# A change to a kernel

A Trainium2 kernel in raw Bass. Each change is traced through the code before it is run; then its result is given, and at the end why.

## The inputs

From the reference program:

~~~python
D_MODEL = 1024
BATCH = 1
SEQ = 256
DEPTH = 2
PLE_DIM = 256
EPS = 1e-6
N_ATTN_HEADS = 8
N_BUCKETS = 32
MAX_DISTANCE = 128
SC_WIDTH = D_MODEL // 2
CONV_WIDTH = 3
SWA_HEADS = N_ATTN_HEADS
SWA_KV_HEADS = 2
SWA_HEAD_DIM = (D_MODEL // 2) // SWA_HEADS
SWA_WINDOW = 128
SWA_BLOCK = 128
SWA_Q_WIDTH = SWA_HEADS * SWA_HEAD_DIM
SWA_KV_WIDTH = SWA_KV_HEADS * SWA_HEAD_DIM
D_IN_EVEN = 3 * SC_WIDTH + SWA_Q_WIDTH + 2 * SWA_KV_WIDTH
MOBA_HEADS = N_ATTN_HEADS
MOBA_HEAD_DIM = D_MODEL // MOBA_HEADS
MOBA_BLOCK = 256
MOBA_TOPK = 3
MOBA_Q_CHUNK = 32
D_FF = ((8 * D_MODEL // 3 + 127) // 128) * 128
N_EXPERTS = 8
TOP_K = 2
D_FF_EXPERT = 7 * D_MODEL // 2
N_EVEN = (DEPTH + 1) // 2
N_ODD = DEPTH // 2
kernel_name = "hybrid_conv_swa_moba_moe_trunk"
_drawn_inputs = setup_inputs
def setup_inputs(seed: int = 0) -> dict:
    key = jax.random.key(seed)
    ks = iter(jax.random.split(key, 40))
    f32 = jnp.float32
    def dense(shape, fan_in):
        return jax.random.normal(next(ks), shape, f32) * (fan_in ** -0.5)
    def gain(shape):
        return 1.0 + 0.05 * jax.random.normal(next(ks), shape, f32)
    return {
        "x": jax.random.normal(next(ks), (BATCH, SEQ, D_MODEL), f32),
        "p": jax.random.normal(next(ks), (DEPTH, BATCH, SEQ, PLE_DIM), f32),
        "rel_bias": 0.5 * jax.random.normal(next(ks), (N_BUCKETS, N_ATTN_HEADS), f32),
        "final_norm": gain((D_MODEL,)),
        "e_norm_mix": gain((N_EVEN, D_MODEL)),
        "e_w_in": dense((N_EVEN, D_MODEL, D_IN_EVEN), D_MODEL),
        "e_conv_w": dense((N_EVEN, CONV_WIDTH, SC_WIDTH), CONV_WIDTH),
        "e_sinks": 0.5 * jax.random.normal(next(ks), (N_EVEN, SWA_HEADS), f32),
        "e_w_out": dense((N_EVEN, SC_WIDTH + SWA_Q_WIDTH, D_MODEL), SC_WIDTH + SWA_Q_WIDTH),
        "e_norm_ffn": gain((N_EVEN, D_MODEL)),
        "e_ffn_gate": dense((N_EVEN, D_MODEL, D_FF), D_MODEL),
        "e_ffn_up": dense((N_EVEN, D_MODEL, D_FF), D_MODEL),
        "e_ffn_down": dense((N_EVEN, D_FF, D_MODEL), D_FF),
        "e_norm_ple": gain((N_EVEN, D_MODEL)),
        "e_ple_gate": dense((N_EVEN, D_MODEL, D_MODEL), D_MODEL),
        "e_ple_proj": dense((N_EVEN, PLE_DIM, D_MODEL), PLE_DIM),
        "o_norm_mix": gain((N_ODD, D_MODEL)),
        "o_w_qkv": dense((N_ODD, D_MODEL, 3 * D_MODEL), D_MODEL),
        "o_w_o": dense((N_ODD, D_MODEL, D_MODEL), D_MODEL),
        "o_norm_ffn": gain((N_ODD, D_MODEL)),
        "o_router": dense((N_ODD, D_MODEL, N_EXPERTS), D_MODEL),
        "o_exp_gate": dense((N_ODD, N_EXPERTS, D_MODEL, D_FF_EXPERT), D_MODEL),
        "o_exp_up": dense((N_ODD, N_EXPERTS, D_MODEL, D_FF_EXPERT), D_MODEL),
        "o_exp_down": dense((N_ODD, N_EXPERTS, D_FF_EXPERT, D_MODEL), D_FF_EXPERT),
        "o_norm_ple": gain((N_ODD, D_MODEL)),
        "o_ple_gate": dense((N_ODD, D_MODEL, D_MODEL), D_MODEL),
        "o_ple_proj": dense((N_ODD, PLE_DIM, D_MODEL), PLE_DIM),
    }
def setup_inputs(seed=0):
    import zlib
    import numpy as np
    out = dict(_drawn_inputs(seed))
    spreads = {}
    factors = {'e_sinks': 4.742, 'o_norm_ple': 66.872, 'e_norm_ple': 3.262, 'o_norm_mix': 2.96}
    for name, (base, spread) in spreads.items():
        noise = np.random.default_rng([zlib.crc32(name.encode()), seed]).standard_normal(out[name].shape)
        drawn = base * np.exp(spread * noise) if base else spread * noise
        out[name] = jnp.asarray(drawn.astype(out[name].dtype))
    for name, factor in factors.items():
        out[name] = (out[name] * factor).astype(out[name].dtype)
    return out
~~~

## The kernel

This version passes the check below. Parts that the changes do not touch are left out, as marked.

~~~python
from contextlib import ExitStack
import numpy as np
import concourse.bass as bass
from concourse import mybir
F32 = mybir.dt.float32
F32R = mybir.dt.float32r
I32 = mybir.dt.int32
ALU = mybir.AluOpType
ACT = mybir.ActivationFunctionType
AX = mybir.AxisListType.X
P = 128
SEQ, D, HEADS, BUCKETS, PLE = 256, 1024, 8, 32, 256
TT = SEQ // P
KC = D // P
EPS = 1e-6
HALF = 512
MASKED = -1e30
DIAGS = 3 * P
SC = D // 2
SWA_D, SWA_KV, SWA_WINDOW = 64, 2, 128
MOBA_D = D // HEADS
D_FF = 2816
PAIRS = D_FF // (2 * P)
EXPERTS, TOP_K, D_FFE = 8, 2, 3584
BLOCKS = D_FFE // HALF
EXTRA = 3
JOBS = EXPERTS + EXTRA
TILE = 2048
RAW, SPLIT = 6, 3
Q0_T, KV_T, CONV_T = 0, 2, 3
OUT0_T = 9
FFN_T = 13
PLE0_T = FFN_T + 3 * PAIRS
QKV_T = PLE0_T + 5
OUT1_T = QKV_T + 3 * HEADS // 2
PROJ1_T = OUT1_T + 4
MOE_T = PROJ1_T + 1
JOB_TILES = 6 * BLOCKS
GATE1_T = MOE_T
assert JOB_TILES % RAW == 0 and RAW % SPLIT == 0
C_IDENT, C_TRI, C_IOTA, C_ONES = 0, P, 2 * P, 3 * P
C_BEFORE = 4 * P
C_EIDX = C_BEFORE + EXPERTS * EXPERTS
C_END = C_EIDX + EXPERTS
# ... lines 45 to 64 left out
def trunk(nc, x, p, rel_bias, final_norm, e_norm_mix, e_w_in, e_conv_w, e_sinks, e_w_out,
# ... lines 66 to 70 left out
    diag_dram = nc.dram_tensor("diag_scratch", (HEADS, 2 * DIAGS), F32, kind="Internal").ap()
    with ExitStack() as ctx:
        def sb(name, shape, dt=F32):
            return ctx.enter_context(nc.sbuf_tensor(name, shape, dt))
        def sem(name):
            return ctx.enter_context(nc.semaphore(name))
# ... lines 77 to 80 left out
        xn = sb("xn", [P, TT, D])
# ... lines 82 to 97 left out
        ssq = sb("ssq", [P, 4, TT])
# ... lines 99 to 120 left out
        sig = work[:, 2 * D:4 * D].rearrange("p (b n) -> p b n", b=4)
# ... lines 122 to 137 left out
        bank = [ctx.enter_context(nc.psum_tensor(f"bank{i}", [P, HALF], F32)) for i in range(8)]
        tile_loaded = [sem(f"tile_loaded{i}") for i in range(RAW)]
        hi_made, lo_made, tile_used = sem("hi_made"), sem("lo_made"), sem("tile_used")
        x_loaded, cst_loaded = [sem("x_loaded0"), sem("x_loaded1")], sem("cst_loaded")
# ... lines 142 to 151 left out
        h_ready, squares_made, xn_ready = sem("h_ready"), sem("squares_made"), sem("xn_ready")
# ... lines 153 to 162 left out
        gated_made = sem("gated_made")
        sig_made, proj_made = sem("sig_made"), sem("proj_made")
# ... lines 165 to 173 left out
        y_made, scatter_ready, scatter_added = sem("y_made"), sem("scatter_ready"), sem("scatter_added")
        out_stored = sem("out_stored")
        sum_ready = sem("sum_ready")
        block = ctx.enter_context(nc.Block())
        def last_job(eng):
            eng.wait_ge(jobs_ready, 1)
            return eng.value_load(job_int[0:1, 3:4], min_val=EXPERTS - 1, max_val=JOBS - 1)
        def each_job(eng, body):
            with eng.Fori(0, EXPERTS - 1) as j:
                body(j)
            last = last_job(eng)
            with eng.If(last > EXPERTS - 1):
                with eng.Fori(EXPERTS - 1, last) as j:
                    body(j)
            body(last, last=True)
            return last + 1
        def by_group(tile, regrouped):
            if regrouped:
                v = tile.rearrange("p (k j g d) -> p g k j d", k=4, j=4, g=SWA_KV)
            else:
                v = tile.rearrange("p (k g j d) -> p g k j d", k=4, g=SWA_KV, j=4)
            return [v[:, g] for g in range(SWA_KV)]
        def head_out(layer, hd, dst):
            if layer == 0:
                lanes = slice(SWA_D * (hd % 2), SWA_D * (hd % 2) + SWA_D)
                return dst[lanes, 4 + hd // 2, :], bank[7][lanes, 0:SEQ]
            return dst[:, hd, :], bank[7][:, 0:SEQ]
        def qkv_beside(hd):
            i = 3 * (hd // 2) + 3
            return [] if hd >= HEADS - 2 else [i + 2] if hd % 2 else [i, i + 1]
        QUARTERS = [(half, t) for half in range(2) for t in range(TT)]
        def norm_groups(i):
            first = 0 if i == 3 else 4
            return [(g, half, t, bank[first + g]) for g, (half, t) in enumerate(QUARTERS)]
        def wait_sum(eng, done, b, n):
            eng.wait_ge(*((tile_used, n + 1) if b == 3 else (sum_ready, 3 * done + b + 1)))
        @block.sync
        def _(sp):
            def load(n, src, slot=None):
                if slot is not None or n >= RAW:
                    sp.wait_ge(lo_made, n - RAW + 1)
                slot = n % RAW if slot is None else slot
                sp.dma_start(raw[:, slot].rearrange("p (c n) -> p c n", c=src.shape[1]), src)\
                  .then_inc(tile_loaded[slot], 16)
            def cols_of(w, c0, n, k0=0, k=KC):
                return w[k0 * P:(k0 + k) * P, c0:c0 + n].rearrange("(c p) n -> p c n", p=P)
            def rows_of(w, pair):
                return w[pair * 2 * P:(pair + 1) * 2 * P, :].rearrange("(c p) n -> p c n", p=P)
            for t in range(TT):
                sp.dma_start(h[:, t], x[0, t * P:(t + 1) * P, :]).then_inc(x_loaded[t], 16)
            w_in = e_w_in[0]
            for i in range(2):
                load(Q0_T + i, cols_of(w_in, 3 * SC, HALF, 4 * i, 4))
            load(KV_T, cols_of(w_in, 4 * SC, 2 * P))
            for i in range(2):
                for part, first in enumerate((SC, 2 * SC, 0)):
                    load(CONV_T + 3 * i + part, cols_of(w_in, first + i * 2 * P, 2 * P))
            for i in range(4):
                load(OUT0_T + i, rows_of(e_w_out[0], i))
# ... lines 233 to 255 left out
            def expert(j, e):
                base = MOE_T + JOB_TILES * j
                halves = tuple(enumerate(((eg, 0), (eg, 4), (eu, 0), (eu, 4))))
                for i, (w, k) in halves:
                    load(base + i, w[e, 0, :, k:k + 4], slot=(MOE_T + i) % RAW)
                with sp.Fori(1, BLOCKS) as b:
                    for i, (w, k) in halves:
                        load(base + 6 * b + (i - 2), w[e, b, :, k:k + 4], slot=(MOE_T + 4 + i) % RAW)
                    for i in range(2):
                        load(base + 6 * b + (i + 2), ed[e, 2 * b + (i - 2)], slot=(MOE_T + 8 + i) % RAW)
                for i in range(2):
                    load(base + (JOB_TILES - 2 + i), ed[e, 2 * BLOCKS - 2 + i], slot=(MOE_T + 4 + i) % RAW)
# ... lines 268 to 275 left out
            for q in range(4):
                t, cols = q // 2, slice(q % 2 * HALF, (q % 2 + 1) * HALF)
                sp.wait_ge(xn_ready, 4 * 6 + q + 1)
                sp.dma_start(out[0, t * P:(t + 1) * P, cols], xn[:, t, cols]).then_inc(out_stored, 16)
            sp.wait_ge(out_stored, 16 * 4)
        @block.gpsimd
        def _(pool):
            def load_gain(i):
                pool.dma_start(gain[:, i % 2], bass.AP(tensor=gains[i].tensor, offset=gains[i].offset, ap=[[0, P], [1, D]]))\
                    .then_inc(gain_loaded[i % 2], 16)
            def load_bias(layer):
                for col, n in ((0, 2 * P), (2 * P, P)):
                    pool.dma_start(bias[:, :, col:col + n],
                                   bass.AP(tensor=diag_dram.tensor, offset=layer * DIAGS,
                                           ap=[[1, P], [2 * DIAGS, HEADS], [1, n]])).then_inc(bias_loaded[layer], 16)
            pool.wait_ge(diag_copied, 2)
            pool.dma_start(diag_dram, diag).then_inc(diag_stored, 16)
            pool.wait_ge(diag_stored, 16)
            load_bias(0)
            pool.dma_start(sink[:, :], bass.AP(tensor=e_sinks.tensor, offset=0, ap=[[0, P], [1, HEADS]])).then_inc(aux_loaded, 16)
            pool.dma_start(taps, e_conv_w[0].rearrange("k (c q) -> (k c) q", q=P)).then_inc(aux_loaded, 16)
            pool.dma_start(p_raw[:, 0], p[0, 0].rearrange("(t q) n -> q t n", q=P)).then_inc(aux_loaded, 16)
            pool.dma_start(p_raw[:, 1], p[1, 0].rearrange("(t q) n -> q t n", q=P)).then_inc(aux_loaded, 16)
            pool.dma_start(r_raw[:, :, :], o_router[0].rearrange("(c q) e -> q c e", q=P)).then_inc(aux_loaded, 16)
            load_gain(1)
            pool.wait_ge(negmax_ready, HEADS)
            load_bias(1)
            for i in range(2, 7):
                pool.wait_ge(xn_ready, 4 * (i - 1))
                load_gain(i)
        @block.scalar
        def _(act):
# ... lines 308 to 312 left out
               .then_inc(first_gain_loaded, 16)
            def split(n, slot=None, rounds=None):
                slot = n % RAW if slot is None else slot
                rounds = n // RAW if rounds is None else rounds
                act.wait_ge(tile_loaded[slot], 16 * rounds + 16)
                act.activation(w_hi[:, slot % SPLIT], raw[:, slot], ACT.Copy).then_inc(hi_made, 1)
            def load_table(use, function):
                act.activation(table_probe[:, use:use + 1], cst[0:1, 0:1], function)
            def step(n, slot=None, rounds=None):
                act.wait_ge(tile_used, n + 1)
                split(n + SPLIT if slot is None else None, None if slot is None else (slot + SPLIT) % RAW, rounds)
            def norm(i, between):
                for t in range(TT):
                    for half in range(2):
                        act.wait_ge(*((h_ready, 4 * (i - 1) + 2 * t + half + 1) if i else (x_loaded[t], 16)))
                        at = slice(half * HALF, (half + 1) * HALF)
                        act.activation(xn[:, t, at], h[:, t, at], ACT.Square, scale=D ** -0.5,
                                       accum_out=ssq[:, half, t:t + 1]).then_inc(squares_made, 1)
                if i == 6:
                    return
                between()
                for g, half, t, b in norm_groups(i):
                    act.wait_ge(xT_ready, 4 * i + g + 1)
                    act.activation(x_hi[:, 4 * half:4 * half + 4, t * P:(t + 1) * P],
                                   b[:, :].rearrange("p (c t) -> p c t", c=4), ACT.Copy).then_inc(x_hi_made, 1)
            def attention(layer, lead, extra):
                first = layer * HEADS
                def exponentials(hd):
                    a = first + hd
                    s, st = score[:, a % 2], stat[:, a % 2]
                    act.wait_ge(negmax_ready, a + 1)
                    act.activation(s[:, 0:P], s[:, 0:P], ACT.Exp, bias=st[:, 1, 0:1], accum_out=st[:, 2, 0:1])
                    if layer == 0:
                        act.activation(st[:, 3, :], st[:, 1, :], ACT.Exp, bias=sink[:, hd:hd + 1])
                    act.activation(s[:, P:DIAGS], s[:, P:DIAGS], ACT.Exp, bias=st[:, 1, 1:2],
                                   accum_out=st[:, 2, 1:2]).then_inc(exp_made, 1)
                def output(hd):
                    act.wait_ge(oT_ready, first + hd + 1)
                    dst, src = head_out(layer, hd, m_hi)
                    act.activation(dst, src, ACT.Copy).then_inc(oT_hi_made, 1)
                exponentials(0)
                exponentials(1)
                lead()
                for hd in range(HEADS):
                    extra(hd)
                    if hd:
                        output(hd - 1)
                    act.wait_ge(probT_ready, first + hd + 1)
                    if hd == 0:
                        act.wait_ge(diag_stored, 16)
                    act.activation(probT[:, hd % 2], bank[6][:, 0:DIAGS], ACT.Copy).then_inc(probT_made, 1)
                    if hd + 2 < HEADS:
                        exponentials(hd + 2)
                output(HEADS - 1)
            def split_q(n):
                act.wait_ge(tile_loaded[n], 16)
                for dst, src in zip(by_group(w_hi[:, n], True), by_group(raw[:, n], False)):
                    ins = act.activation(dst, src, ACT.Copy)
                ins.then_inc(hi_made, 1)
# ... lines 372 to 374 left out
            step(Q0_T)
            act.wait_ge(tile_used, Q0_T + 2)
            for j in range(4):
                act.activation(q0T[:, j], bank[j][:, 0:SEQ], ACT.Copy).then_inc(q0_made, 1)
            split(Q0_T + 1 + SPLIT)
            act.wait_ge(tile_used, KV_T + 1)
            act.activation(k0T, bank[4][:, 0:SEQ], ACT.Copy).then_inc(kv0_made, 1)
            act.activation(v0, bank[5][:, 0:SEQ].rearrange("p (t n) -> p t n", t=TT), ACT.Copy).then_inc(kv0_made, 1)
# ... lines 383 to 389 left out
            def beside(hd):
                if hd < 4:
                    conv_tile(hd + 2)
                elif hd % 2:
                    step(OUT0_T + hd // 2 - 2)
            def conv_tile(n):
                act.wait_ge(tile_used, CONV_T + n + 1)
                i, part = n // 3, n % 3
                if part == 0:
                    if i:
                        act.wait_ge(conv_made, 1)
                    act.activation(c_sb, bank[(3 * i) % 4][:, :].rearrange("p (j t) -> p j t", j=2), ACT.Copy).then_inc(c_made, 1)
                if part == 2:
                    act.wait_ge(conv_made, i + 1)
                    act.activation(m_hi[:, 2 * i:2 * i + 2], conv_a, ACT.Copy).then_inc(conv_hi_made, 1)
                split(CONV_T + n + SPLIT)
# ... lines 406 to 410 left out
            def ffn_up(n, i, parity, slot, rounds):
                step(n, slot, rounds[0])
                if not isinstance(i, int):
                    act.wait_ge(hid_made, i)
                act.activation(silu, bank[0][:, :], ACT.Silu).then_inc(silu_made, 1)
                act.wait_ge(hid_made, i + 1)
                act.activation(hid_hi[parity], hid.rearrange("p (j t) -> p j t", j=2), ACT.Copy).then_inc(hid_hi_made, 1)
                step(n + 1, (slot + 1) % RAW, rounds[1])
            def rounds(n):
                return (n + SPLIT) // RAW
            ffn_up(FFN_T, 0, 0, FFN_T % RAW, (rounds(FFN_T), rounds(FFN_T + 1)))
            with act.Fori(0, (PAIRS - 1) // 2) as r:
                for u in range(2):
                    n = FFN_T + 2 + 3 * u
                    ffn_up(n + 6 * r, 1 + u + 2 * r, 1 - u, n % RAW, (rounds(n) + r, rounds(n + 1) + r))
                    step(n + 2 + 6 * r, (n + 2) % RAW, rounds(n + 2) + r)
            def sigmoids(done, n):
                for b in range(4):
                    wait_sum(act, done, b, n)
                    act.activation(sig[:, b], bank[4 + b][:, :], ACT.Sigmoid).then_inc(sig_made, 1)
            norm(2, lambda: step(PLE0_T - 1))
            for i in range(3):
                step(PLE0_T + i)
            load_table(1, ACT.Sigmoid)
            sigmoids(2, PLE0_T + 4)
            norm(3, lambda: step(PLE0_T + 3))
            load_table(2, ACT.Exp)
            split(PLE0_T + 4 + SPLIT)
            def qkv_tile(i):
                act.wait_ge(tile_used, QKV_T + i + 1)
                pair, part = i // 3, i % 3
                if part < 2:
                    dst, src = (q1T, k1T)[part][:, 2 * pair:2 * pair + 2], bank[i % 4][:, :].rearrange("p (j t) -> p j t", j=2)
                else:
                    dst, src = v1[:, :, pair * 2 * P:(pair + 1) * 2 * P], bank[i % 4][:, :].rearrange("p (t n) -> p t n", t=TT)
                act.activation(dst, src, ACT.Copy).then_inc(qkv1_made, 1)
                split(QKV_T + i + SPLIT)
            def beside1(hd):
                for i in qkv_beside(hd):
                    qkv_tile(i)
                if hd >= HEADS - 2:
                    step(OUT1_T + hd - HEADS + 2)
# ... lines 453 to 463 left out
            load_table(3, ACT.Silu)
            act.wait_ge(tile_used, PROJ1_T + 1)
            for b in range(4):
                act.activation(proj1[:, b], bank[b][:, :], ACT.Copy).then_inc(proj_made, 1)
            def gathered(j):
                for half in range(2):
                    act.wait_ge(gather_ready, 2 * j + (half + 1))
                    act.activation(x_hi[:, 4 * half:4 * half + 4, 0:P],
                                   bank[4 + half][:, :].rearrange("p (c t) -> p c t", c=4), ACT.Copy).then_inc(xg_hi_made, 1)
            def expert(j, last=False):
                done = JOB_TILES * j
                def st(k, b=None):
                    n = MOE_T + k
                    r = (n + SPLIT) // RAW + (JOB_TILES // RAW) * j
                    if b is None:
                        step(n + done, n % RAW, r)
                    else:
                        step(n + done + 6 * b, n % RAW, r + b)
                def silu_of():
                    act.activation(silu, bank[0][:, :], ACT.Silu).then_inc(e_silu_made, 1)
                def hidT_of(b):
                    act.wait_ge(hidT_ready, BLOCKS * j + b + 1)
                    act.activation(hidT_hi, bank[2][:, :].rearrange("p (c t) -> p c t", c=4), ACT.Copy).then_inc(hidT_hi_made, 1)
# ... lines 487 to 504 left out
                for half in range(2):
                    act.wait_ge(*((tile_used, done + (MOE_T + JOB_TILES)) if half else (y_ready, j + 1)))
                    act.activation(y_sb[:, half * HALF:(half + 1) * HALF], bank[6 + half][:, :], ACT.Copy).then_inc(y_made, 1)
                if not last:
                    st(JOB_TILES - 1)
# ... lines 510 to 518 left out
        PASSES = ((0, 1), (1, 0), (0, 0))
        @block.tensor
        def _(pe):
            def three(dst, stat_hl, mov_hl, start, stop, tick=None):
                for i, (a, b) in enumerate(PASSES):
                    mm = pe.matmul(dst, stat_hl[a], mov_hl[b], start=start and i == 0, stop=stop and i == 2)
                if tick is not None:
                    mm.then_inc(tick, 1)
            def w_tile(slot, n):
                return [w[:, slot % SPLIT].rearrange("p (c n) -> p c n", n=n) for w in (w_hi, w_lo)]
            def both(pair, *at):
                return [t[at] for t in pair]
            XHL, MHL = (x_hi, x_lo), (m_hi, m_lo)
            ALL = slice(None)
            def wait_tile(n):
                pe.wait_ge(lo_made, n + 1)
            def wait_chunks(norm, k):
                pe.wait_ge(x_lo_made, 4 * norm + 2 + 2 * (k // 4))
            def up_tile(n, b, slot=None, norm=None):
                wait_tile(n)
                w = w_tile(n if slot is None else slot, 2 * P)
                for f in range(2):
                    for k in range(KC):
                        if norm is not None and f == 0 and k in (0, 4):
                            wait_chunks(norm, k)
                        three(bank[b][:, f * SEQ:(f + 1) * SEQ], both(w, ALL, k, slice(f * P, (f + 1) * P)),
                              both(XHL, ALL, k), k == 0, k == KC - 1, tile_used if (f, k) == (1, KC - 1) else None)
            def token_tile(n, b, first, cols, tick):
                w = w_tile(n, 2 * P)
                for t in range(TT):
                    for k in range(KC):
                        three(bank[b][:, t * cols:(t + 1) * cols], both(XHL, ALL, k, slice(t * P, (t + 1) * P)),
                              both(w, ALL, k, slice(first, first + cols)), k == 0, k == KC - 1,
                              tick if (t, k) == (TT - 1, KC - 1) else None)
            def down_tile(n, a, c0, b0, start, stop, slot=None, last=False, norm=None, chunks=(0, 1)):
                wait_tile(n)
                w = w_tile(n if slot is None else slot, D)
                for b in range(4):
                    t, half = b // 2, b % 2
                    if norm is not None and b in (0, 2):
                        wait_chunks(norm, 2 * b)
                    for kk in chunks:
                        three(bank[b0 + b][:, :], both(a, ALL, c0 + kk, slice(t * P, (t + 1) * P)),
                              both(w, ALL, kk, slice(half * HALF, (half + 1) * HALF)),
                              start and kk == 0, stop and kk == 1,
                              None if kk == 0 else tile_used if b == 3 else sum_ready if last else None)
            def norm(i):
                for g, half, t, b in norm_groups(i):
                    pe.wait_ge(xn_ready, 4 * i + g + 1)
                    for c in range(4):
                        at = (4 * half + c) * P
                        mm = pe.transpose(b[:, c * P:(c + 1) * P], xn[:, t, at:at + P], ident)
                    mm.then_inc(xT_ready, 1)
            def attention(layer, qT_of, kT_of, v_of, lead, extra, out_tile):
                def scores(hd):
                    a = layer * HEADS + hd
                    b = bank[4 + a % 2]
                    if hd >= 2:
                        pe.wait_ge(negmax_ready, a - 1)
                    if layer == 1:
                        pe.wait_ge(qkv1_made, 3 * (hd // 2) + 2)
                    q, k = qT_of(hd), kT_of(hd)
                    pe.matmul(b[:, 0:P], q[:, 0:P], k[:, 0:P], start=True, stop=True)
                    pe.matmul(b[:, P:DIAGS], q[:, P:SEQ], k, start=True, stop=True).then_inc(scores_ready, 1)
                def output(hd):
                    a = layer * HEADS + hd
                    if layer == 1:
                        pe.wait_ge(qkv1_made, 3 * (hd // 2) + 3)
                    pe.wait_ge(probT_made, a + 1)
                    if hd:
                        pe.wait_ge(oT_lo_made, a)
                    o = head_out(layer, hd, m_hi)[1]
                    v, pT = v_of(hd), probT[:, hd % 2]
                    pe.matmul(o[:, 0:P], v[0], pT[:, 0:P], start=True, stop=True)
                    pe.matmul(o[:, P:SEQ], v[0], pT[:, P:2 * P], start=True, stop=False)
                    pe.matmul(o[:, P:SEQ], v[1], pT[:, 2 * P:DIAGS], start=False, stop=True).then_inc(oT_ready, 1)
                scores(0)
                scores(1)
                lead()
                for hd in range(HEADS):
                    a = layer * HEADS + hd
                    extra(hd)
                    if hd:
                        output(hd - 1)
                    pe.wait_ge(probs_ready, a + 1)
                    for c in range(3):
                        mm = pe.transpose(bank[6][:, c * P:(c + 1) * P], score[:, a % 2, c * P:(c + 1) * P], ident)
                    mm.then_inc(probT_ready, 1)
                    if hd + 2 < HEADS:
                        scores(hd + 2)
                out_tile(2)
                output(HEADS - 1)
                out_tile(3, (0,))
                out_tile(3, (1,))
# ... lines 613 to 633 left out
            def group(hd):
                return slice(SWA_D * (hd // 4), SWA_D * (hd // 4) + SWA_D)
            def out_tile(i, chunks=(0, 1)):
                if i == 0:
                    pe.wait_ge(conv_lo_made, 2)
                if i >= 2:
                    pe.wait_ge(oT_lo_made, 4 * i - 6 + 2 * chunks[-1])
                down_tile(OUT0_T + i, MHL, 2 * i, 0, i == 0, i == 3, last=i == 3, chunks=chunks)
            def beside(hd):
                if hd < 4:
                    conv_tile(hd + 2)
                else:
                    out_tile(hd // 2 - 2, (hd % 2,))
            def conv_tile(n):
                if n == 1:
                    pe.wait_ge(taps_made, 1)
                if n == 4:
                    pe.wait_ge(c_made, 1)
                if n == 5:
                    pe.wait_ge(conv_made, 1)
                up_tile(CONV_T + n, n % 4)
# ... lines 655 to 668 left out
            norm(1)
            HHL = [(hid_hi[parity], hid_lo[parity]) for parity in range(2)]
            up_tile(FFN_T, 0, norm=1)
            up_tile(FFN_T + 1, 1)
            pe.wait_ge(memsets_done, 2)
            for b in range(4, 8):
                for q in range(4):
                    pe.matmul(bank[b][:, q * P:(q + 1) * P], zeros_r[:, :], zeros_r[:, :], start=q == 0, stop=False,
                              skip_group_check=True)
            def acc_down(n, a, slot, last):
                wait_tile(n)
                w = w_tile(slot, D)
                for b in range(4):
                    t, half = b // 2, b % 2
                    for kk in range(2):
                        for i, (s, m) in enumerate(PASSES):
                            mm = pe.matmul(bank[4 + b][:, :], a[s][:, kk, t * P:(t + 1) * P],
                                           w[m][:, kk, half * HALF:(half + 1) * HALF], start=False,
                                           stop=last and (kk, i) == (1, 2), skip_group_check=True)
                    if b == 3:
                        mm.then_inc(tile_used, 1)
                    elif last:
                        mm.then_inc(sum_ready, 1)
            with pe.Fori(0, (PAIRS - 1) // 2) as r:
                for u in range(2):
# ... lines 694 to 701 left out
            acc_down(PLE0_T - 1, HHL[(PAIRS - 1) % 2], PLE0_T - 1, True)
            def gate(i, n, at):
                norm(i)
                for g in range(4):
                    down_tile(n + g, XHL, 2 * g, 4, g == 0, g == 3, at + g, last=g == 3, norm=None if g else i)
            down_tile(PLE0_T, (p_hi[:, 0], p_lo[:, 0]), 0, 0, True, True)
            gate(2, PLE0_T + 1, PLE0_T + 1)
            norm(3)
            def qkv_tile(i):
                if i >= 4:
                    pe.wait_ge(qkv1_made, i - 3)
                if i % 3 < 2:
                    up_tile(QKV_T + i, i % 4, norm=None if i else 3)
                else:
                    wait_tile(QKV_T + i)
                    token_tile(QKV_T + i, i % 4, 0, 2 * P, tile_used)
            def out_tile(i, chunks=(0, 1)):
                if i == 0:
                    pe.wait_ge(qkv1_made, 12)
                pe.wait_ge(oT_lo_made, HEADS + 2 * i + 1 + chunks[-1])
                down_tile(OUT1_T + i, MHL, 2 * i, 0, i == 0, i == 3, last=i == 3, chunks=chunks)
            def beside1(hd):
                for i in qkv_beside(hd):
                    qkv_tile(i)
                if hd >= HEADS - 2:
                    out_tile(hd - HEADS + 2)
# ... lines 728 to 744 left out
            PHL = (p_hi[:, 1], p_lo[:, 1])
# ... lines 746 to 754 left out
            def gather(j):
                pe.wait_ge(pick_made, j + 1)
                for c in range(KC):
                    for t in range(TT):
                        mm = pe.matmul(bank[4 + c // 4][:, (c % 4) * P:(c % 4 + 1) * P], xn[:, t, c * P:(c + 1) * P],
                                       pick[:, t], start=t == 0, stop=t == TT - 1)
                    if c % 4 == 3:
                        mm.then_inc(gather_ready, 1)
            def scatter(j):
                pe.wait_ge(y_made, 2 * j + 2)
                pe.wait_ge(place_made, j + 1)
                for q in range(4):
                    pe.matmul(bank[2 + q][:, :], place[:, (q // 2) * P:(q // 2 + 1) * P],
                              y_sb[:, (q % 2) * HALF:(q % 2 + 1) * HALF], start=True, stop=True).then_inc(scatter_ready, 1)
            def expert(j, last=False):
                def up(k, b=None):
                    for i in range(4):
                        if b is not None and i == 2:
                            turn(b - 1)
                        n = MOE_T + k + i
                        wait_tile(n + JOB_TILES * j if b is None else n + JOB_TILES * j + 6 * b)
                        if b is None and i < 2:
                            pe.wait_ge(xg_lo_made, 2 * j + (i + 1))
                        w = w_tile(n, HALF)
                        for kk in range(4):
                            three(bank[i // 2][:, :], both(XHL, ALL, 4 * (i % 2) + kk, slice(0, P)), both(w, ALL, kk),
                                  (i % 2, kk) == (0, 0), (i % 2, kk) == (1, 3), tile_used if kk == 3 else None)
                def down(k, b, prev, stop):
                    pe.wait_ge(hidT_lo_made, BLOCKS * j + prev + 1)
                    for i in range(2):
                        n = MOE_T + k + i
                        wait_tile(n + JOB_TILES * j if b is None else n + JOB_TILES * j + 6 * b)
                        w = w_tile(n, D)
                        for half in range(2):
# ... lines 789 to 793 left out
                            if half:
                                mm.then_inc(tile_used, 1)
                            elif stop and i:
                                mm.then_inc(y_ready, 1)
                def turn(b):
                    pe.wait_ge(e_hid_made, BLOCKS * j + b + 1)
                    for c in range(4):
                        mm = pe.transpose(bank[2][:, c * P:(c + 1) * P], hid[:, c * P:(c + 1) * P], ident)
                    mm.then_inc(hidT_ready, 1)
# ... lines 803 to 828 left out
        def _(ve):
            steps = [0]
            def link(ins):
                ins.then_inc(vec_step, 1)
                steps[0] += 1
                ve.wait_ge(vec_step, steps[0])
            def split(n, slot=None):
                slot = n % RAW if slot is None else slot % RAW
                ve.wait_ge(hi_made, n + 1)
                ve.tensor_tensor(w_lo[:, slot % SPLIT], raw[:, slot], w_hi[:, slot % SPLIT], ALU.subtract).then_inc(lo_made, 1)
            def norm(i, between=None):
                v, a, b, y = ssq[:, 0], ssq[:, 2], ssq[:, 3], rstd[:, :]
                ve.wait_ge(squares_made, 4 * (i + 1))
                link(ve.scalar_tensor_tensor(out=v, in0=v, scalar=EPS, in1=ssq[:, 1], op0=ALU.add, op1=ALU.add))
                link(ve.tensor_scalar(y.bitcast(I32), v.bitcast(I32), -0.5, float(0x5F3759DF), ALU.mult, ALU.add))
                for _ in range(3):
                    link(ve.tensor_tensor(a, y, y, ALU.mult))
                    link(ve.scalar_tensor_tensor(out=b, in0=a, scalar=-0.5, in1=v, op0=ALU.mult, op1=ALU.mult))
                    link(ve.scalar_tensor_tensor(out=y, in0=b, scalar=1.5, in1=y, op0=ALU.add, op1=ALU.mult))
                ve.wait_ge(*((gain_loaded[i % 2], 16 * ((i + 1) // 2)) if i else (first_gain_loaded, 16)))
                for half, t in QUARTERS if i < 6 else [(half, t) for t in range(TT) for half in range(2)]:
                    at = slice(half * HALF, (half + 1) * HALF)
                    ve.scalar_tensor_tensor(out=xn[:, t, at], in0=h[:, t, at], scalar=rstd[:, t:t + 1], in1=gain[:, i % 2, at],
                                            op0=ALU.mult, op1=ALU.mult).then_inc(xn_ready, 1)
                if i == 6:
                    return
                if between is not None:
                    between()
                for g, half, t, b in norm_groups(i):
                    ve.wait_ge(x_hi_made, 4 * i + g + 1)
                    at = (slice(None), slice(4 * half, 4 * half + 4), slice(t * P, (t + 1) * P))
                    ve.tensor_tensor(x_lo[at], b[:, :].rearrange("p (c t) -> p c t", c=4), x_hi[at],
                                     ALU.subtract).then_inc(x_lo_made, 1)
            def add_banks(first, done, n):
                for t in range(TT):
                    for half in range(2):
                        wait_sum(ve, done, 2 * t + half, n)
                        at = h[:, t, half * HALF:(half + 1) * HALF]
                        ve.tensor_tensor(at, at, bank[first + 2 * t + half][:, :], ALU.add).then_inc(h_ready, 1)
            def attention(layer, scale, lead, extra):
                first = layer * HEADS
                def maxima(hd):
                    a = first + hd
                    s, st = score[:, a % 2], stat[:, a % 2]
                    ve.wait_ge(scores_ready, a + 1)
                    if hd == 0:
                        ve.wait_ge(bias_loaded[layer], 32)
                    link(ve.scalar_tensor_tensor(out=s, in0=bank[4 + a % 2][:, 0:DIAGS], scalar=scale, in1=bias[:, hd, ::-1],
                                                 op0=ALU.mult, op1=ALU.add))
                    ve.tensor_reduce(st[:, 0, 0:1], s[:, 0:P], AX, ALU.max)
                    link(ve.tensor_reduce(st[:, 0, 1:2], s[:, P:DIAGS], AX, ALU.max))
                    if layer == 0:
                        ve.tensor_scalar(st[:, 1, :], st[:, 0, :], sink[:, hd:hd + 1], -1.0, ALU.max, ALU.mult)\
                            .then_inc(negmax_ready, 1)
                    else:
                        ve.tensor_scalar(st[:, 1, :], st[:, 0, :], -1.0, None, ALU.mult).then_inc(negmax_ready, 1)
                def output(hd):
                    ve.wait_ge(oT_hi_made, first + hd + 1)
                    dst, src = head_out(layer, hd, m_lo)
                    ve.tensor_tensor(dst, src, head_out(layer, hd, m_hi)[0], ALU.subtract).then_inc(oT_lo_made, 1)
                maxima(0)
                maxima(1)
                lead()
                for hd in range(HEADS):
                    a = first + hd
                    s, st = score[:, a % 2], stat[:, a % 2]
                    ve.wait_ge(exp_made, a + 1)
                    if layer == 0:
                        link(ve.tensor_tensor(st[:, 2], st[:, 2], st[:, 3], ALU.add))
                    link(ve.reciprocal(st[:, 4], st[:, 2]))
                    ve.tensor_scalar(s[:, 0:P], s[:, 0:P], st[:, 4, 0:1], None, ALU.mult)
                    ve.tensor_scalar(s[:, P:DIAGS], s[:, P:DIAGS], st[:, 4, 1:2], None, ALU.mult).then_inc(probs_ready, 1)
                    extra(hd)
                    if hd:
                        output(hd - 1)
                    if hd + 2 < HEADS:
                        maxima(hd + 2)
                output(HEADS - 1)
# ... lines 907 to 911 left out
            for t in range(TT):
                ve.wait_ge(x_loaded[t], 16)
            def split_q(n):
                ve.wait_ge(hi_made, n + 1)
                for dst, src, hi in zip(by_group(w_lo[:, n], True), by_group(raw[:, n], False), by_group(w_hi[:, n], True)):
                    ins = ve.tensor_tensor(dst, src, hi, ALU.subtract)
                ins.then_inc(lo_made, 1)
# ... lines 919 to 932 left out
            def beside(hd):
                if hd < 4:
                    conv_tile(hd + 2)
                elif hd % 2:
                    split(OUT0_T + hd // 2 - 2 + SPLIT)
            def conv_tile(n):
                i, part = n // 3, n % 3
                ve.wait_ge(tile_used, CONV_T + n + 1)
                ps = bank[n % 4][:, :].rearrange("p (j t) -> p j t", j=2)
                if part == 1:
# ... lines 943 to 953 left out
                if part == 2:
                    ve.tensor_tensor(conv_a, conv_y, ps, ALU.mult).then_inc(conv_made, 1)
                    ve.wait_ge(conv_hi_made, i + 1)
                    ve.tensor_tensor(m_lo[:, 2 * i:2 * i + 2], conv_a, m_hi[:, 2 * i:2 * i + 2], ALU.subtract)\
# ... lines 958 to 965 left out
            def hidden(n, i):
                ve.wait_ge(tile_used, n + 1)
                ve.wait_ge(silu_made, i + 1)
                if not isinstance(i, int):
                    ve.wait_ge(hid_lo_made, i)
                ve.tensor_tensor(hid, silu, bank[1][:, :], ALU.mult).then_inc(hid_made, 1)
            def hidden_lo(i, parity):
                ve.wait_ge(hid_hi_made, i + 1)
                ve.tensor_tensor(hid_lo[parity], hid.rearrange("p (j t) -> p j t", j=2), hid_hi[parity],
                                 ALU.subtract).then_inc(hid_lo_made, 1)
# ... lines 976 to 978 left out
            split(FFN_T + 1 + SPLIT)
            with ve.Fori(0, (PAIRS - 1) // 2) as r:
                for u in range(2):
                    n = FFN_T + 2 + 3 * u
                    i = 1 + u + 2 * r
                    split(n + SPLIT + 6 * r, n + SPLIT)
                    hidden(n + 1 + 6 * r, i)
                    hidden_lo(i, 1 - u)
                    split(n + 1 + SPLIT + 6 * r, n + 1 + SPLIT)
                    split(n + 2 + SPLIT + 6 * r, n + 2 + SPLIT)
            add_banks(4, 1, PLE0_T - 1)
            def embed(l, proj):
                for t in range(TT):
                    for half in range(2):
                        b = 2 * t + half
                        ve.wait_ge(sig_made, 4 * l + b + 1)
                        ve.tensor_tensor(sig[:, b], sig[:, b], proj(b), ALU.mult).then_inc(gated_made, 1)
                        ve.wait_ge(gated_made, 4 * l + b + 1)
                        at = h[:, t, half * HALF:(half + 1) * HALF]
                        ve.tensor_tensor(at, at, sig[:, b], ALU.add).then_inc(h_ready, 1)
            norm(2)
            for i in range(-1, 3):
                split(PLE0_T + i + SPLIT)
            embed(0, lambda b: bank[b][:, :])
            norm(3)
            split(PLE0_T + 3 + SPLIT)
            split(PLE0_T + 4 + SPLIT)
            def beside1(hd):
                for i in qkv_beside(hd):
                    split(QKV_T + i + SPLIT)
                if hd >= HEADS - 2:
                    split(OUT1_T + hd - HEADS + 2 + SPLIT)
# ... lines 1011 to 1016 left out
            E = EXPERTS
            R = lambda a, n: route[:, a:a + n]
# ... lines 1019 to 1037 left out
            link(ve.tensor_reduce(top, logit, AX, ALU.max))
            ve.tensor_scalar(negtop, top, -1.0, None, ALU.mult).then_inc(route_exp_ready, 1)
            for t in range(TT):
                mine = logit[:, t].unsqueeze(2).broadcast_to((P, E, E))
# ... lines 1042 to 1062 left out
            def picks(j):
                ve.tensor_copy(job[:, :, :, :], jobs[:, bass.ds(j, 1), :, :]).then_inc(job_read, 1)
                ve.wait_ge(job_read, j + 1)
                for t in range(TT):
                    ve.tensor_scalar(pick_g[:, t], iota, job[:, 0, 0, t:t + 1], job[:, 0, 1, t:t + 1], ALU.is_equal, ALU.mult)
                for t in range(TT):
                    ins = ve.tensor_scalar(pick[:, t], iota, job[:, 0, 0, t:t + 1], None, ALU.is_equal)
                ins.then_inc(pick_made, 1)
            def gathered(j):
                for half in range(2):
                    ve.wait_ge(xg_hi_made, 2 * j + (half + 1))
                    at = x_lo[:, 4 * half:4 * half + 4, 0:P]
                    ve.tensor_tensor(at, bank[4 + half][:, :].rearrange("p (c t) -> p c t", c=4),
                                     x_hi[:, 4 * half:4 * half + 4, 0:P], ALU.subtract).then_inc(xg_lo_made, 1)
            def scattered(j, quarters, last=False):
                for q in quarters:
                    ve.wait_ge(scatter_ready, 4 * j + (q + 1))
                    at = h[:, q // 2, (q % 2) * HALF:(q % 2 + 1) * HALF]
                    ve.tensor_tensor(at, at, bank[2 + q][:, :], ALU.add).then_inc(h_ready if last else scatter_added, 1)
            def expert(j, last=False):
                def lo(k, b=None):
                    n = MOE_T + k + SPLIT
                    split(n + JOB_TILES * j if b is None else n + JOB_TILES * j + 6 * b, n)
                def hidden_of(k, b, looped):
                    n = MOE_T + k + 1 + JOB_TILES * j
                    ve.wait_ge(tile_used, n + 6 * b if looped else n)
                    ve.wait_ge(e_silu_made, BLOCKS * j + b + 1)
                    ve.tensor_tensor(hid, silu, bank[1][:, :], ALU.mult).then_inc(e_hid_made, 1)
                def hidT_of(b):
                    ve.wait_ge(hidT_hi_made, BLOCKS * j + b + 1)
                    ve.tensor_tensor(hidT_lo, bank[2][:, :].rearrange("p (c t) -> p c t", c=4), hidT_hi,
                                     ALU.subtract).then_inc(hidT_lo_made, 1)
# ... lines 1095 to 1117 left out
            split(OUT1_T + 3 + SPLIT)
            ve.memset(y_sb[:, 0:HALF], 0.0).then_inc(y_made, 1)
            ve.memset(y_sb[:, HALF:D], 0.0).then_inc(y_made, 1)
            ve.memset(place, 0.0).then_inc(place_made, 1)
            gathered(0)
# ... lines 1123 to 1148 left out
_INS = ["x", "p", "rel_bias", "final_norm", "e_norm_mix", "e_w_in", "e_conv_w", "e_sinks", "e_w_out",
# ... lines 1150 to 1152 left out
def kernel(**inputs):
    import concourse.bacc as _bacc
    from concourse.bass_utils import run_bass_kernel_spmd as _run
    nc = _bacc.Bacc("TRN2", target_bir_lowering=False, num_devices=1)
    arrays = {f"in_{name}": np.ascontiguousarray(inputs[name]) for name in _INS}
    consts, onehots = shape_constants()
    arrays["in_consts"], arrays["in_onehots"] = consts, onehots
    args = [nc.dram_tensor(n, a.shape, mybir.dt.from_np(a.dtype), kind="ExternalInput").ap() for n, a in arrays.items()]
    out = nc.dram_tensor("out_0", (1, SEQ, D), F32, kind="ExternalOutput").ap()
    trunk(nc, *args, out)
    r = _run(nc, [arrays], core_ids=[0])
    return r.results[0]["out_0"]
~~~

## The check

Each version is built for the chip and then run in the instruction-level simulator with its race detector on. The run must end, and the outputs must be finite and agree with the reference within bounds. A version can fail by a data race, a semaphore race, a deadlock, NaN or inf, wrong values, a read of memory that it has not written, or a refusal by the build. The simulator fills memory that was never written with NaN and refuses most reads of bytes that still belong to an earlier tile. The race detector takes semaphore waits and drains, with what follows from them, as order. Queue order serves between TensorE's matmuls and transposes, except in the row-tile case below; on another engine it does not order a compute instruction's write after an earlier compute instruction's read, whatever the distance. It also counts as data races, when nothing orders them, two engines on one PSUM bank and 32-partition quadrant, reads included; two matmuls from different row tiles of one tiling mode into one bank and quadrant; and two Pool instructions in which different Q7 cores both read or both write the same 16 partitions, the cores being counted from each operand's start partition. A wait on an engine's compute instruction covers its earlier compute instructions. Most reads of SBUF or PSUM bytes last written under another tensor's name are refused, padding included.

## Change 1, to the kernel above

~~~diff
--- before.py
+++ after.py
@@ -202,11 +202,12 @@
             i = 3 * (hd // 2) + 3
             return [] if hd >= HEADS - 2 else [i + 2] if hd % 2 else [i, i + 1]
         QUARTERS = [(half, t) for half in range(2) for t in range(TT)]
+        BANKS = [2 * t + half for half, t in QUARTERS]
         def norm_groups(i):
             first = 0 if i == 3 else 4
-            return [(g, half, t, bank[first + g]) for g, (half, t) in enumerate(QUARTERS)]
+            return [(g, half, t, bank[first + 2 * t + half]) for g, (half, t) in enumerate(QUARTERS)]
         def wait_sum(eng, done, b, n):
-            eng.wait_ge(*((tile_used, n + 1) if b == 3 else (sum_ready, 3 * done + b + 1)))
+            eng.wait_ge(*((tile_used, n + 1) if b == 3 else (sum_ready, 3 * done + BANKS.index(b) + 1)))
         @block.sync
         def _(sp):
             def load(n, src, slot=None):
@@ -322,12 +323,11 @@
                 act.wait_ge(tile_used, n + 1)
                 split(n + SPLIT if slot is None else None, None if slot is None else (slot + SPLIT) % RAW, rounds)
             def norm(i, between):
-                for t in range(TT):
-                    for half in range(2):
-                        act.wait_ge(*((h_ready, 4 * (i - 1) + 2 * t + half + 1) if i else (x_loaded[t], 16)))
-                        at = slice(half * HALF, (half + 1) * HALF)
-                        act.activation(xn[:, t, at], h[:, t, at], ACT.Square, scale=D ** -0.5,
-                                       accum_out=ssq[:, half, t:t + 1]).then_inc(squares_made, 1)
+                for q, (half, t) in enumerate(QUARTERS if i not in (0, 5) else [(half, t) for t in range(TT) for half in range(2)]):
+                    act.wait_ge(*((h_ready, 4 * (i - 1) + q + 1) if i else (x_loaded[t], 16)))
+                    at = slice(half * HALF, (half + 1) * HALF)
+                    act.activation(xn[:, t, at], h[:, t, at], ACT.Square, scale=D ** -0.5,
+                                   accum_out=ssq[:, half, t:t + 1]).then_inc(squares_made, 1)
                 if i == 6:
                     return
                 between()
@@ -425,7 +425,7 @@
                     ffn_up(n + 6 * r, 1 + u + 2 * r, 1 - u, n % RAW, (rounds(n) + r, rounds(n + 1) + r))
                     step(n + 2 + 6 * r, (n + 2) % RAW, rounds(n + 2) + r)
             def sigmoids(done, n):
-                for b in range(4):
+                for b in BANKS:
                     wait_sum(act, done, b, n)
                     act.activation(sig[:, b], bank[4 + b][:, :], ACT.Sigmoid).then_inc(sig_made, 1)
             norm(2, lambda: step(PLE0_T - 1))
@@ -553,10 +553,10 @@
             def down_tile(n, a, c0, b0, start, stop, slot=None, last=False, norm=None, chunks=(0, 1)):
                 wait_tile(n)
                 w = w_tile(n if slot is None else slot, D)
-                for b in range(4):
+                for b in BANKS:
                     t, half = b // 2, b % 2
-                    if norm is not None and b in (0, 2):
-                        wait_chunks(norm, 2 * b)
+                    if norm is not None and b < 2:
+                        wait_chunks(norm, 4 * b)
                     for kk in chunks:
                         three(bank[b0 + b][:, :], both(a, ALL, c0 + kk, slice(t * P, (t + 1) * P)),
                               both(w, ALL, kk, slice(half * HALF, (half + 1) * HALF)),
@@ -678,7 +678,7 @@
             def acc_down(n, a, slot, last):
                 wait_tile(n)
                 w = w_tile(slot, D)
-                for b in range(4):
+                for b in BANKS:
                     t, half = b // 2, b % 2
                     for kk in range(2):
                         for i, (s, m) in enumerate(PASSES):
@@ -860,11 +860,10 @@
                     ve.tensor_tensor(x_lo[at], b[:, :].rearrange("p (c t) -> p c t", c=4), x_hi[at],
                                      ALU.subtract).then_inc(x_lo_made, 1)
             def add_banks(first, done, n):
-                for t in range(TT):
-                    for half in range(2):
-                        wait_sum(ve, done, 2 * t + half, n)
-                        at = h[:, t, half * HALF:(half + 1) * HALF]
-                        ve.tensor_tensor(at, at, bank[first + 2 * t + half][:, :], ALU.add).then_inc(h_ready, 1)
+                for half, t in QUARTERS:
+                    wait_sum(ve, done, 2 * t + half, n)
+                    at = h[:, t, half * HALF:(half + 1) * HALF]
+                    ve.tensor_tensor(at, at, bank[first + 2 * t + half][:, :], ALU.add).then_inc(h_ready, 1)
             def attention(layer, scale, lead, extra):
                 first = layer * HEADS
                 def maxima(hd):
@@ -988,14 +987,13 @@
                     split(n + 2 + SPLIT + 6 * r, n + 2 + SPLIT)
             add_banks(4, 1, PLE0_T - 1)
             def embed(l, proj):
-                for t in range(TT):
-                    for half in range(2):
-                        b = 2 * t + half
-                        ve.wait_ge(sig_made, 4 * l + b + 1)
-                        ve.tensor_tensor(sig[:, b], sig[:, b], proj(b), ALU.mult).then_inc(gated_made, 1)
-                        ve.wait_ge(gated_made, 4 * l + b + 1)
-                        at = h[:, t, half * HALF:(half + 1) * HALF]
-                        ve.tensor_tensor(at, at, sig[:, b], ALU.add).then_inc(h_ready, 1)
+                for q, (half, t) in enumerate(QUARTERS):
+                    b = 2 * t + half
+                    ve.wait_ge(sig_made, 4 * l + q + 1)
+                    ve.tensor_tensor(sig[:, b], sig[:, b], proj(b), ALU.mult).then_inc(gated_made, 1)
+                    ve.wait_ge(gated_made, 4 * l + q + 1)
+                    at = h[:, t, half * HALF:(half + 1) * HALF]
+                    ve.tensor_tensor(at, at, sig[:, b], ALU.add).then_inc(h_ready, 1)
             norm(2)
             for i in range(-1, 3):
                 split(PLE0_T + i + SPLIT)
~~~

### Trace

1. Inventory, in diff order.
 - New list `BANKS`: QUARTERS is (0,0),(0,1),(1,0),(1,1) as (half, t), so BANKS = [0, 2, 1, 3].
 - `norm_groups`: group g moves from bank first+g to bank first+2t+half. This touches PE transposes, the ACT x_hi copies and the DVE x_lo subtractions.
 - `wait_sum`: the sum_ready target uses the position of b in BANKS.
 - ACT `norm`: square order and h_ready targets; touches xn, ssq, squares_made.
 - `sigmoids`: bank order; touches sig, sig_made.
 - `down_tile`: bank order and the two chunk waits on x_lo_made.
 - `acc_down`: bank order on banks 4 to 7.
 - `add_banks`: order of h updates, h_ready.
 - `embed`: order of h and sig updates, with sig_made and gated_made targets.

2. BANKS and `wait_sum`. The increments in `down_tile` are `tile_used if b == 3 else sum_ready if last else None`. With order 0, 2, 1, 3, bank 3 remains last, so tile_used still ends the tile. For done=0: bank 0 raises sum_ready to 1, bank 2 to 2, bank 1 to 3. The waits are 3*0+index+1, giving bank 0→1, bank 2→2, bank 1→3. For done=2 they are 7, 8, 9. Does a one-chunk call upset this? `out_tile(3, (0,))` has only kk=0 and ticks nothing; `out_tile(3, (1,))` ticks once per bank. The counts agree.

3. `acc_down`. For the last tile it increments sum_ready after each of 0, 2, 1 and tile_used after 3. `add_banks(4, 1, PLE0_T - 1)` waits for 4, 5, 6 and tile_used PLE0_T, reading banks 4, 6, 5, 7. PE writes bank 6 while DVE may read bank 4, then bank 5 while DVE reads 6: these are different banks. In earlier trips the four accumulators are independent, so order changes no sum. The Trainium skill's PSUM page says matmuls start and complete in program order, so a tick on one bank's last matmul covers that bank.

4. `norm_groups` and the writes that follow it. Groups now use, with first=4: g0 (half 0, t 0) bank 4; g1 (0,1) bank 6; g2 (1,0) bank 5; g3 (1,1) bank 7. PE `norm`, ACT and DVE all iterate the same list, so each reads the bank that its group was transposed into. Group counts (xn_ready 4i+g+1, xT_ready, x_hi_made, x_lo_made) follow g, and DVE writes xn in QUARTERS order for i<6, unchanged. Each bank receives four 128-column transposes, 512 in all, as before.

5. Can the gate overwrite a bank still being read for x_lo? `gate` calls `down_tile(n + g, XHL, 2 * g, 4, ...)` with norm for g=0. At b=0 the wait is `wait_chunks(norm, 0)`: x_lo_made >= 4*norm+2. Groups 0 and 1 are then finished, which frees banks 4 and 6. The code writes bank 4, then bank 6 with no further wait: both are free. At b=1, `wait_chunks(norm, 4 * b)` has k=4 and asks for 4*norm+4, so groups 2 and 3 are finished and banks 5 and 7 are free. Had the old bank map stayed, bank 6 would have been in use here; the paired change of `norm_groups` closes it. Data: chunks 0 and 1 for both t lie in half 0, thus in groups 0 and 1. Later tiles start after +4.

6. The other followers of a norm. Norm 1: `up_tile(FFN_T, 0, norm=1)` writes bank 0, and has waited +4 at k=4, before the zero matmuls touch banks 4 to 7. Norm 3, first=0: `up_tile(QKV_T, 0, norm=3)` writes bank 0 after +2; bank 0 belongs to g0. Its k=4 wait gives +4 before tile 1 writes bank 1. Norm 4: `gather` into banks 4 and 5 follows pick_made, which DVE raises after its norm. The router lines and the start of layer 0 are left out; whether a router matmul writes bank 5 after only a +2 wait cannot be settled from the printed lines.

7. Bank state before each norm. Transposes wait for xn_ready, which comes after squares_made 4(i+1), hence after every h_ready of that stage. For norm 2 that means add_banks has read all of 4 to 7; for norm 3, embed has read proj banks 0 to 3; for norm 5, the scatter banks 2 to 5 have been added, and y banks 6 and 7 were copied before the scatter.

8. h_ready producers against ACT squares. Norm 1: add_banks raises 1..4 in order (0,0),(0,1),(1,0),(1,1); squares wait 1..4 for the same quarters. Norm 2: 5..8 from FFN. Norm 3: 9..12 from embed, same order. Norm 4: 13..16, by the same `add_banks` function if its left-out call is like the first. Norm 5: producer is `scattered(..., last)`, which writes q//2 as t and q%2 as half, so it is t-major; the list for i in (0, 5) is t-major as well, targets 17..20. Norm 6: embed(1) gives 21..24 in QUARTERS order, and i=6 uses QUARTERS. Norm 0 waits x_loaded[t], independent of q. Every target meets its own quarter.

9. Does the square order expose xn or ssq? Squares overwrite xn as scratch. The first wait of each norm is still 4(i-1)+1, and earlier readers of xn were finished under the same first wait. Within a norm the squares write each of their four ssq elements once, and DVE waits for all four squares. DVE norm 6 keeps its t-major xn writes, which the output DMA counts with q//2, q%2; untouched.

10. `sigmoids` against `embed`. For l=0, sig_made 1, 2, 3, 4 correspond to sig 0, 2, 1, 3. Embed at q=1 is (half 0, t 1), b=2, waiting 2: sig[:, 2], written second. q=2 gives b=1, waiting 3: written third. gated_made goes up once per q and is waited at 4l+q+1, so the in-place product is ordered before its add. For l=1 the base is 4. Sigmoid b=2 waits sum_ready 8, bank 6's tick; it reads bank 6 as PE works on 5.

11. Reordered first writes into banks 0 to 3. `down_tile(PLE0_T, ..., 0, 0, True, True)` writes bank 0, then 2, then 1. Banks 2 and 3 were last read by the layer 0 add, before norm 1. Banks 0 and 1 held the last FFN pair; their readers precede the hid_lo that the final accumulation consumes, though the wait there is partly left out. `out_tile(0)` waits conv_lo_made 2, after every read of the conv banks; layer 1 waits qkv1_made 12. The early turn of bank 2 meets no pending reader. Operands and engines are unchanged in kind.

12. Weighing. Every producer and consumer that changed order changed together, and scatter's exception is handled by the (0, 5) list. The riskiest new access is the gate's write of bank 6 as its second bank, closed by `bank[first + 2 * t + half]` with `wait_chunks(norm, 4 * b)`. A left-out router write into bank 5 is the remaining doubt. The forecast is a pass.

Verdict before the run: it passes the check (chance of passing: 88 in 100).

### Result

The version passed the check. It also gave the right result on a Trainium2 chip.

## Why change 1 passed

A near version failed with a data race:

~~~text
RaceCondition: Single-core race (core 0)
WRITE(h) without proper synchronization with prior op READ(h) which is Activation instruction #743, but this WRITE is only synchronized with Activation instructions through #740.
Prior Instruction I-1426 : ACT Activation wait:S[h_ready]>=18 out=[dt.float32@xn_set+1024:[[2048, 128], [1, 512]], dt.float32@ssq_set+1:[[8, 128], [1, 1]]] in=[dt.float32@h_set+1024:[[2048, 128], [1, 512]], 0, 0.03125, 0] func=ActivationFunctionType.Square  update:S[squares_made]++1
[cut]
~~~

From that version to this one:

~~~diff
--- before.py
+++ after.py
@@ -324,5 +324,5 @@
                 split(n + SPLIT if slot is None else None, None if slot is None else (slot + SPLIT) % RAW, rounds)
             def norm(i, between):
-                for q, (half, t) in enumerate(QUARTERS if i else [(half, t) for t in range(TT) for half in range(2)]):
+                for q, (half, t) in enumerate(QUARTERS if i not in (0, 5) else [(half, t) for t in range(TT) for half in range(2)]):
                     act.wait_ge(*((h_ready, 4 * (i - 1) + q + 1) if i else (x_loaded[t], 16)))
                     at = slice(half * HALF, (half + 1) * HALF)
~~~

The pass holds because each reordered producer changes together with its consumers. `wait_sum` uses `BANKS.index(b)`, and `norm_groups` moves group 1 to bank 6, so the gate's second write lands where `wait_chunks(norm, 4 * b)` has already shown x_lo finished.

The place most easily broken is norm 5. Its h comes from `scattered`, which the change leaves alone: `h[:, q // 2, (q % 2) * HALF:(q % 2 + 1) * HALF]` runs t-major. Its final ticks 17, 18, 19, 20 mark (t, half) = (0,0), (0,1), (1,0), (1,1).

The near version's `QUARTERS if i` made norm 5 half-major. At q=1 it waited for 4*(5-1)+1+1 = 18 and then read h[:, 1, 0:512]. That is the message's `S[h_ready]>=18` with `h_set+1024` and `ssq_set+1`. The DVE add to that quarter gives tick 19, so the read and that write were unordered; the add is likely the unnamed WRITE.

`QUARTERS if i not in (0, 5)` makes the q=1 square read (0,1) at 18 and the q=2 square read (1,0) at 19. The deciding rule comes from the code and the message: a counted wait covers only the writes that its ticks actually follow. Before the change, `2 * t + half + 1` gave norm 5 the same t-major targets.

The trace in hindsight. The forecast was right. Step 8 decided it: it ran each norm's h_ready producer against the squares and found that norm 5 alone is fed t-major by `scattered`, with targets 17 to 20. That is exactly the fault of the near version.



Step 6 left open a router matmul on bank 5, its lines being left out; the pass shows no race there in the simulator, and the chip run gave the right values. Step 8 assumed the left-out layer 1 `add_banks` call, step 11 the partly left-out end of the FFN. Step 10's sum_ready 8 is the layer 0 call; the layer 1 sigmoid call is left out.

To carry over. When a change reorders a loop whose waits count ticks of a shared semaphore, list every producer of that semaphore and check, per use, that the n-th tick still belongs to the n-th piece read, above all for a producer that the change leaves in the old order.
